# A change to a kernel

A Trainium2 kernel in raw Bass. Each change is traced through the code before it is run; then its result is given, and at the end why.

## The inputs

From the reference program:

~~~python
D_MODEL = 1024
BATCH = 1
SEQ = 256
DEPTH = 2
SC_WIDTH = D_MODEL // 2
SC_KERNEL = 3
MLA_HEADS = 8
MLA_NOPE = 64
MLA_ROPE = 32
MLA_V = 64
MLA_Q_RANK = 384
MLA_KV_RANK = 256
ROPE_BASE = 10000.0
Q_BLOCK = 128
IN_COLS = 3 * SC_WIDTH + MLA_Q_RANK + MLA_KV_RANK + MLA_ROPE
MIX_WIDTH = SC_WIDTH + MLA_HEADS * MLA_V
CONF_KERNEL = 31
CONF_WIDTH = D_MODEL
D_FF = 4 * D_MODEL
N_EVEN = (DEPTH + 1) // 2
N_ODD = DEPTH // 2
EPS = 1e-6
DEPTH_2 = 1
HEAD_DIM = 64
ROPE_THETA = 10000.0
NORM_EPS = 1e-6
NEG_INF = -1e30
DIFF_HEADS = 4
DIFF_V_DIM = 2 * HEAD_DIM
DIFF_WIDTH = DIFF_HEADS * DIFF_V_DIM
NSA_HEADS = 8
NSA_KV_GROUPS = 2
NSA_HEADS_PER_GROUP = NSA_HEADS // NSA_KV_GROUPS
NSA_WIDTH = NSA_HEADS * HEAD_DIM
KV_COLS = NSA_KV_GROUPS * HEAD_DIM
CMP_BLOCK = 32
CMP_STRIDE = 16
CMP_HIDDEN = 4 * HEAD_DIM
SLC_BLOCK = 64
SLC_TOPK = 16
WINDOW = 512
NSA_Q_BLOCK = 64
N_BRANCHES = 3
MIX_WIDTH_2 = DIFF_WIDTH + NSA_WIDTH
_drawn_inputs = setup_inputs
def setup_inputs(seed=0):
    out = dict(first_inputs(seed))
    for name, value in second_inputs(seed + 1).items():
        if name != "x":
            out[name + "_2"] = value
    return out
def setup_inputs(seed=0):
    import zlib
    import numpy as np
    out = dict(_drawn_inputs(seed))
    spreads = {}
    factors = {'even_q_norm': 8.0,
     'even_kv_norm': 7.534,
     'odd_b_pw1': 3.904,
     'odd_ln_b': 4.138,
     'lambda_q1_2': 200.0,
     'lambda_q2_2': 8.0,
     'lambda_k2_2': 8.0,
     'diff_subln_2': 3.244,
     'k_cmp_pos_2': 64.0,
     'v_cmp_pos_2': 4.585,
     'ffn_post_norm_2': 3.014,
     'lambda_k1_2': 8.0,
     'k_cmp_w1_2': 5.223,
     'k_cmp_w2_2': 5.025}
    for name, (base, spread) in spreads.items():
        noise = np.random.default_rng([zlib.crc32(name.encode()), seed]).standard_normal(out[name].shape)
        drawn = base * np.exp(spread * noise) if base else spread * noise
        out[name] = jnp.asarray(drawn.astype(out[name].dtype))
    for name, factor in factors.items():
        out[name] = (out[name] * factor).astype(out[name].dtype)
    return out
~~~

## The kernel

This version passes the check below. Parts that the changes do not touch are left out, as marked.

~~~python
from contextlib import ExitStack
import numpy as np
import concourse.bass as bass
from concourse import mybir
F32 = mybir.dt.float32
F32R = mybir.dt.float32r
BF16 = mybir.dt.bfloat16
I32 = mybir.dt.int32
ALU = mybir.AluOpType
ACT = mybir.ActivationFunctionType
AX = mybir.AxisListType.X
ds = bass.ds
P = 128
T = 256
M = T // P
D = 1024
KD = D // P
EPS = 1e-6
# ... lines 19 to 32 left out
HD = 64
# ... lines 34 to 40 left out
C_ID, C_CAUSAL = 0, 128
# ... lines 42 to 105 left out
FIRST = {}
_n = 0
for _name, _count in STAGES:
    FIRST[_name] = _n
# ... lines 110 to 113 left out
class Steps:
    def __init__(self, eng, sem):
        self.eng, self.sem, self.count, self.turn, self.per = eng, sem, 0, None, 0
    def link(self, ins):
        self.count += 1
        ins.then_inc(self.sem, 1)
        self.eng.wait_ge(self.sem, self.count if self.turn is None else self.turn * self.per + self.count)
    def enter(self, turn, per):
        self.turn, self.per, self.at = turn, per, self.count
# ... lines 123 to 125 left out
        self.turn = None
def two_blocks(nc, a, out):
    with ExitStack() as ctx:
# ... lines 129 to 131 left out
        def S(name):
            if name not in sems:
                sems[name] = ctx.enter_context(nc.semaphore(name))
            return sems[name]
# ... lines 136 to 142 left out
        gain = [sb(f"gain{i}", [P, D]) for i in range(4)]
# ... lines 144 to 146 left out
        st = sb("st", [P, 192])
        arena = sb("arena", [P, 10752])
        ident = cst[:, C_ID:C_ID + P]
        causal = cst[:, C_CAUSAL:C_CAUSAL + P]
        def AR(at, *dims, p=P, p0=0):
            n = int(np.prod(dims))
            v = arena[p0:p0 + p, at:at + n]
            if len(dims) == 2:
                return v.rearrange("p (a b) -> p a b", a=dims[0])
            if len(dims) == 3:
                return v.rearrange("p (a b c) -> p a b c", a=dims[0], b=dims[1])
            if len(dims) == 4:
                return v.rearrange("p (a b c d) -> p a b c d", a=dims[0], b=dims[1], c=dims[2])
            return v
        hb = AR(0, 4, T)
        htmp = AR(1024, 4, T)
        gsum, usum = AR(2048, 2, T), AR(2560, 2, T)
        esum = AR(3072, 2, T)
# ... lines 165 to 180 left out
        taps_w = [AR(4864, D, p=TAPS, p0=p0) for p0 in (0, 64)]
        rawb = AR(5888, 2048)
        sel_raw = AR(7936, 2, P)
        pq = AR(8192, 2, D)
# ... lines 185 to 192 left out
        nqt = [v.rearrange("p (a b d) -> p a b d", a=4, b=3) for v in (
            gain[0][:, 0:768], AR(7168, 768))]
        nqT_swap = gain[3][:, :].rearrange("p (a t) -> p a t", a=4)
# ... lines 196 to 220 left out
        posi = sb("posi", [P, M], I32)
        lamn = sb("lamn", [P, 1])
        mask_id = sb("mask_id", [P, P], BF16)
        mask_neg = sb("mask_neg", [P, P], BF16)
        ssh = st[:, 144:148]
# ... lines 226 to 236 stand in the diff
        first_row_2 = AR(5688, M, P)
        ss = st[:, 0:2]
        rstd = st[:, 2:4]
        mhalf = st[:, 4:12]
        ss4, rs4 = st[:, 12:16], st[:, 16:20]
        mv = st[:, 20:24].rearrange("p (m c) -> p m c", m=2)
        bns = st[:, 24:48].rearrange("p (m h c) -> p m h c", m=2, h=2)
        ss8, rs8 = st[:, 48:56], st[:, 56:64]
        nmx = [st[:, 72 + 4 * i:76 + 4 * i] for i in range(2)]
        rsum = [st[:, 80 + 4 * i:84 + 4 * i] for i in range(2)]
        rinv = [st[:, at:at + 4] for at in (88, 92, 64, 68)]
        subln = st[:, 172:173]
        ln_shift = st[:, 173:174]
        Z_GROUPS = ((0, 1), (1, 1), (2, 2), (4, 2), (6, 2))
        cf = [st[:, 96 + 4 * i:100 + 4 * i] for i in range(2)]
        lam4 = st[:, 106:110]
        cmx = st[:, 112:128]
        crs = st[:, 128:144]
# ... lines 255 to 262 left out
        ps = ctx.enter_context(nc.psum_tensor("ps", [P, 8, 512], F32))
        ACC, UP = 0, 4
        TURN_BANK = (ACC, ACC, ACC, ACC, UP, ACC)
# ... lines 266 to 319 left out
        for c, (n0, n) in enumerate(W2C):
# ... lines 321 to 344 left out
        with nc.Block() as block:
            @block.sync
            def _(sp):
# ... lines 348 to 355 left out
                def load_gain(s, src):
                    if s >= 4:
                        sp.wait_ge(S("gain_used"), max(s, 6) - 3)
                    sp.dma_start(gain[s % 4][:, :], src.partition_broadcast(P)).then_inc(S(f"gain{s % 4}"), 16)
# ... lines 360 to 448 left out
                f0 = FIRST["ffn"]
# ... lines 450 to 454 left out
                with sp.Fori(1, FF_BLOCKS) as i:
                    gate_up(f0 - 1, i, i)
                    load_in_loop(f0 + 1, i, 3, w_down[:, ds((i - 1) * 2, 2), :])
                sp.wait_ge(S("pe_piece"), f0)
# ... lines 459 to 470 left out
            def _(gp):
                me = Steps(gp, S("pool_step"))
                cursor = [0]
                def hi(n):
                    gp.wait_ge(S(f"landed{slot_of(n)}"), landed_at(n))
                    if n >= back(n):
                        gp.wait_ge(S("pe_piece"), n - back(n) + 1)
                    w = width_of(n)
                    gp.tensor_scalar(w_hi[slot_of(n)][:, 0:w], raw[slot_of(n)][:, 0:w], 1.0, 0.0,
                                     ALU.mult, ALU.add).then_inc(S("w_hi"), 1)
                def hi_until(n):
                    while cursor[0] <= min(n, N_PIECES - 1):
                        hi(cursor[0])
                        cursor[0] += 1
# ... lines 485 to 491 left out
                def hi_half(n, j):
# ... lines 493 to 496 left out
                    cursor[0] = n + 1
                gp.memset(mask_id[:, :], 0.0)
                gp.memset(mask_neg[:, :], 0.0).then_inc(S("blank"), 1)
                me.link(gp.memset(mhalf, -0.5))
                squares = [0]
                def row_rsqrt(dst, sums, m, eps=EPS):
                    squares[0] += 2
                    gp.wait_ge(S("ssq"), squares[0])
                    h = sums[:, 2 * m:2 * m + 1]
                    me.link(gp.tensor_scalar(h, h, sums[:, 2 * m + 1:2 * m + 2], eps, ALU.add, ALU.add))
                    gp.tensor_tensor(dst[:, m:m + 1], h, mhalf[:, 0:1], ALU.pow).then_inc(S("rstd"), 1)
                def next_eps(m):
                    squares[0] += 2
                    gp.wait_ge(S("ssq"), squares[0])
                    h, c = ssx[:, 2 * m:2 * m + 1], rs_pre[:, m:m + 1]
                    me.link(gp.tensor_scalar(h, h, ssx[:, 2 * m + 1:2 * m + 2], EPS, ALU.add, ALU.add))
                    me.link(gp.tensor_tensor(h, h, c, ALU.mult))
                    me.link(gp.tensor_tensor(h, h, c, ALU.mult))
                    me.link(gp.tensor_scalar(eps_next[:, m:m + 1], h, h, EPS, ALU.mult, ALU.mult))
                def gains_product(at, g):
                    for q in (g, g + 1):
                        gp.wait_ge(S(f"gain{q % 4}"), 16 * (q // 4 + 1))
                    gp.tensor_tensor(both_gains[at], gain[g % 4][:, :], gain[(g + 1) % 4][:, :], ALU.mult)\
                        .then_inc(S("both_gains"), 1)
                def boundary(s, last):
                    hi_until(last + 1)
                    eps = [eps_next[:, m:m + 1] if s - 1 in SCALE_LATER else EPS for m in range(M)]
# ... lines 524 to 532 stand in the diff
                    row_rsqrt(rs_pre, ssx, 0)
                    gp.wait_ge(S("normed"), all_normed - 2)
                    if s == 4:
                        cursor[0] = last + 3
                        gp.wait_ge(S("w_hi"), cursor[0])
                        hi_until(last + 3)
                        row_rsqrt(rs_post, ssh, 1, eps[1])
                        row_rsqrt(rs_pre, ssx, 1)
                    else:
                        hi_until(last + 2)
                        row_rsqrt(rs_post, ssh, 1, eps[1])
                        row_rsqrt(rs_pre, ssx, 1)
                        cursor[0] = min(last + 4, FIRST["ffn"] + 2) + 1
                        gp.wait_ge(S("w_hi"), cursor[0])
                def first_rsqrt(m):
                    gp.wait_ge(S("first_sq"), 2 * m + 2)
                    h = ssx[:, 2 * m:2 * m + 1]
                    me.link(gp.tensor_scalar(h, h, ssx[:, 2 * m + 1:2 * m + 2], EPS, ALU.add, ALU.add))
                    gp.tensor_tensor(rs_pre[:, m:m + 1], h, mhalf[:, 0:1], ALU.pow).then_inc(S("rstd"), 1)
# ... lines 552 to 557 left out
                means = ssx.rearrange("p (m h) -> p m h", m=M)[:, :, 0].unsqueeze(1).to_broadcast([P, 2, M])
                me.link(gp.tensor_scalar(eps4.rearrange("p (a m) -> p a m", a=2), means, EPS, None, ALU.mult))
                hi_until(FIRST["w_in_tall"] + 2)
                cursor[0] = FIRST["mlp0"]
                gp.wait_ge(S("lat_ssq"), 4)
                me.link(gp.tensor_tensor(ss4, ss4, eps4, ALU.add))
                gp.tensor_tensor(rs4, ss4, mhalf[:, 0:4], ALU.pow).then_inc(S("lat_rstd"), 1)
                gp.wait_ge(S("first_rows"), 1)
                for i, (gate, row) in enumerate(((gate_b, first_row), (gate_c, first_row_2))):
                    gp.wait_ge(S("wide_read"), 2 * i + 2)
                    factor = row.rearrange("p m t -> p (m t)").unsqueeze(1).to_broadcast([P, 4, T])
                    gp.tensor_tensor(gate, gate, factor, ALU.mult).then_inc(S("gate_scaled"), 1)
                    if i == 0:
                        gains_product(0, 1)
                def mlp(n0, s):
# ... lines 573 to 575 left out
                    cursor[0] = n0 + 7
                    gp.wait_ge(S("w_hi"), cursor[0])
# ... lines 578 to 581 left out
                    cursor[0] = n0 + 4 * MLP_BLOCKS
                    boundary(2 * s + 2, n0 + 4 * MLP_BLOCKS - 1)
                gp.wait_ge(S("w_hi"), cursor[0])
                boundary(1, FIRST["mlp0"] - 1)
                mlp(FIRST["mlp0"], 0)
                gp.wait_ge(S("w_hi"), cursor[0])
                hi_until(FIRST["pw2"] + 3)
                for m in range(M):
                    gp.wait_ge(S("ln_stats"), m + 1)
                    me.link(gp.tensor_scalar(ss[:, m:m + 1], mv[:, m, 1:2], EPS, None, ALU.add))
                    gp.tensor_tensor(rstd[:, m:m + 1], ss[:, m:m + 1], mhalf[:, 0:1], ALU.pow)\
                        .then_inc(S("ln_rstd"), 1)
                gp.wait_ge(S("silu"), len(Z_GROUPS))
                gains_product(1, 5)
                boundary(3, FIRST["mlp1"] - 1)
# ... lines 597 to 602 left out
                for par in range(2):
                    ins = gp.tensor_tensor(gate_one[:, par], one.unsqueeze(1).to_broadcast([P, 4, 2, 15]),
                                           gv[:, par, :, :, 0].unsqueeze(3).to_broadcast([P, 4, 2, 15]), ALU.mult)
# ... lines 606 to 615 left out
                for par in range(2):
                    ins = gp.tensor_tensor(pmv[:, par, :, :, 0:15], weighed[:, par],
                                           crv[:, par].unsqueeze(3).to_broadcast([P, 4, 2, 15]), ALU.mult)
                ins.then_inc(S("pcm"), 1)
                gp.wait_ge(S("od"), DH)
                me.link(gp.tensor_scalar(ss8, ss8, 1.0 / P, EPS, ALU.mult, ALU.add))
                me.link(gp.tensor_tensor(rs8, ss8, mhalf, ALU.pow))
# ... lines 623 to 628 stand in the diff
                boundary(5, f0 - 1)
                with gp.Fori(0, FF_BLOCKS - 2) as i:
                    for j in range(3):
                        q = f0 + 3 + j
                        base = landed_at(q)
                        each = 32 if (q - f0 - 2) % 3 < 2 else 16
                        gp.wait_ge(S(f"landed{slot_of(q)}"), i * each + base)
                        gp.wait_ge(S("pe_piece"), i * 3 + (q - FF_RING + 1))
                        gp.sem_inc(S("pool_turn"), 1)
                        gp.tensor_scalar(w_hi[slot_of(q)][:, :], raw[slot_of(q)][:, :], 1.0, 0.0,
# ... lines 639 to 646 stand in the diff
                link = me.link
                tt, stt, tsc = dve.tensor_tensor, dve.scalar_tensor_tensor, dve.tensor_scalar
                cursor = [0]
                def lo(n, turn=0, per=0):
                    w = width_of(n)
                    dve.wait_ge(S("w_hi"), turn * per + n + 1)
                    tt(w_lo[slot_of(n)][:, 0:w], raw[slot_of(n)][:, 0:w],
                       w_hi[slot_of(n)][:, 0:w].bitcast(F32), ALU.subtract).then_inc(S("w_split"), 1)
                def lo_until(n):
                    while cursor[0] <= min(n, N_PIECES - 1):
                        lo(cursor[0])
                        cursor[0] += 1
                def lo_half(n, half):
                    assert cursor[0] == n
# ... lines 661 to 663 left out
                    ins = tt(w_lo[slot_of(n)][:, c], raw[slot_of(n)][:, c], w_hi[slot_of(n)][:, c].bitcast(F32),
# ... lines 665 to 667 left out
                    else:
                        ins.then_inc(S("w_split"), 1)
                        cursor[0] = n + 1
                def piece_done(n, turn=0, per=0):
                    dve.wait_ge(S("pe_piece"), turn * per + n + 1)
                def act_lo(src, k0, n, count, scale=1.0):
                    dve.wait_ge(S("act_hi"), count)
                    dst, high = act_hl[:, k0:k0 + n, T:2 * T], act_hl[:, k0:k0 + n, 0:T].bitcast(F32)
                    if scale == 1.0:
                        tt(dst, src, high, ALU.subtract).then_inc(S("act_lo"), 1)
                    else:
                        stt(dst, src, scale, high, ALU.mult, ALU.subtract).then_inc(S("act_lo"), 1)
# ... lines 680 to 684 left out
                half = (slice(0, 512), slice(512, D))
                def gain_half(m, h):
                    return tt(nrm[:, m, half[h]], tall_out(ACC, m)[:, half[h]], gain[norms[0] % 4][:, half[h]], ALU.mult)
                def post_gain(m, h=None):
                    if m == 0:
                        g = norms[0]
                        dve.wait_ge(S("tile_out"), outs[0] + 1)
                        dve.wait_ge(S(f"gain{g % 4}"), 16 * (g // 4 + 1))
# ... lines 693 to 699 left out
                def pre_tile_1(g):
                    dve.wait_ge(S(f"gain{g % 4}"), 16 * (g // 4 + 1))
                    stt(pre_1, x[:, 1, :], rs_pre[:, 1:2], gain[g % 4][:, :], ALU.mult, ALU.mult).then_inc(S("pre_1"), 1)
                def both_gains_half(at, h):
                    out_1 = tall_out(ACC, 1)[:, half[h]]
                    stt(nrm[:, 1, half[h]], out_1, rs_pre[:, 1:2], both_gains[at][:, half[h]], ALU.mult, ALU.mult)\
                        .then_inc(S("gained_1"), 1)
                def post_half(h):
                    tt(post_1[:, half[h]], tall_out(ACC, 1)[:, half[h]], gain[norms[0] % 4][:, half[h]], ALU.mult)\
                        .then_inc(S("post_1"), 1)
                def add_pre_half(s, h):
                    dve.wait_ge(S("gained_1"), 2 * SCALE_LATER.index(s) + h + 1)
                    stt(nrm[:, 1, half[h]], nrm[:, 1, half[h]], rs_post[:, 1:2], pre_1[:, half[h]], ALU.mult, ALU.add)\
# ... lines 713 to 721 left out
                def pre_tile(m, g):
                    next_rstd()
                    ssqs[0] += 4 if g else 2
                    if m == 0:
                        dve.wait_ge(S(f"gain{g % 4}"), 16 * (g // 4 + 1))
# ... lines 727 to 729 left out
                def post_add_pre(s, m, g):
                    next_rstd()
                    ssqs[0] += 4
                    if m == 0:
                        dve.wait_ge(S(f"gain{g % 4}"), 16 * (g // 4 + 1))
# ... lines 735 to 750 left out
                def boundary_later(s, last):
                    g, at, base = norms[0], SCALE_LATER.index(s), ssqs[0]
                    pre_tile_1(g + 1)
                    lo_until(last + 1)
                    post_gain(0)
                    post_add_pre(s, 0, g + 1)
                    dve.wait_ge(S("both_gains"), at + 1)
                    dve.wait_ge(S("ssq"), base + 3)
                    both_gains_half(at, 0)
                    post_half(0)
                    low_tile(0, TURN_BANK[s])
                    dve.wait_ge(S("ssq"), base + 4)
                    both_gains_half(at, 1)
                    next_rstd()
                    dve.wait_ge(S("pre_1"), at + 1)
                    add_pre_half(s, 0)
                    post_half(1)
                    dve.wait_ge(S("post_1"), 2 * at + 2)
                    add_pre_half(s, 1)
                    low_half(1, TURN_BANK[s], 0)
                    lo_half(last + 2, 0)
                    low_half(1, TURN_BANK[s], 4)
                    lo_half(last + 2, 1)
                    add_post_half(0)
                    add_post_half(1)
                    ssqs[0] = base + 8
                    norms[0] += 2
                    dve.sem_inc(S("gain_used"), 2)
                def boundary(s, last):
                    g = norms[0]
                    lo_until(last + 1)
                    post_gain(0)
                    post_add(0)
                    pre_tile(0, g + 1)
                    post_gain(1, 0)
                    low_tile(0, TURN_BANK[s])
                    post_gain(1, 1)
                    post_add(1)
                    lo_half(last + 2, 0)
                    pre_tile(1, g + 1)
                    if s == 4:
                        lo_half(last + 2, 1)
                    low_tile(1, TURN_BANK[s])
                    if s != 4:
                        lo_half(last + 2, 1)
                    norms[0] += 2
                    dve.sem_inc(S("gain_used"), 2)
# ... lines 798 to 944 left out
                tt(gate_b, gate_b, gate_c, ALU.mult).then_inc(S("ya"), 1)
# ... lines 946 to 1056 left out
                layer_norm(0, 512, D).then_inc(S("normed"), 1)
# ... lines 1058 to 1072 left out
                layer_norm(1, 768, D).then_inc(S("normed_last"), 1)
# ... lines 1074 to 1173 left out
                def compressed_kv():
                    dve.wait_ge(S("cmp_kv"), 1)
                    tsc(kcT, ps[:, ACC + 1, 128:158], 0.5, None, ALU.mult).then_inc(S("kcT"), 1)
                    stt(vsel, ps[:, ACC + 1, 192:256].unsqueeze(1).to_broadcast([P, 8, 64]), 0.5,
                        cst[:, C_BLK:C_BLK + 8].unsqueeze(2).to_broadcast([P, 8, 64]), ALU.mult, ALU.mult)\
                        .then_inc(S("vsel"), 1)
                def compressed_shift():
                    dve.wait_ge(S("cscores"), 1)
                    neg = cst[:, C_CNEG:C_CNEG + 32].rearrange("p (m n) -> p m n", m=2)[:, :, 0:15]
                    for par in range(2):
                        ins = tt(pc[:, par, :, :, 0:15],
                                 ps[:, UP + par, 0:128].rearrange("p (h m n) -> p h m n", h=4, m=2)[:, :, :, 0:15],
                                 neg.unsqueeze(1).to_broadcast([P, 4, 2, 15]), ALU.add)
# ... lines 1187 to 1189 left out
                    tt(pcv, pcv, cmx.unsqueeze(2).to_broadcast([P, 16, 15]), ALU.subtract).then_inc(S("cshift"), 1)
# ... lines 1191 to 1194 left out
                def pair_low_2(p):
                    his[0] += 1
                    act_lo(ps[:, 6 + p % 2, 0:T].unsqueeze(1), 4 + p, 1, his[0])
# ... lines 1198 to 1235 left out
                    dve.wait_ge(S("act_hi"), his[0])
                    stt(act_hl[:, 2 * j:2 * j + 2, T:2 * T], turned(ACC + 2, 2 * j, 2), subln,
                        act_hl[:, 2 * j:2 * j + 2, 0:T].bitcast(F32), ALU.mult, ALU.subtract).then_inc(S("act_lo"), 1)
                lo_until(n + 17)
                pair_low_2(1)
# ... lines 1241 to 1247 stand in the diff
                        dve.wait_ge(S("ff_half"), 2 * i + j + 1)
# ... lines 1249 to 1254 stand in the diff
                def ff_lo(i, dst=hl2):
                    dve.wait_ge(S("ff_hi"), i + 1)
# ... lines 1257 to 1262 stand in the diff
                with dve.Fori(0, FF_BLOCKS - 2) as i:
                    me.enter(i, 1)
                    lo(f0 + 4, i, 3)
                    lo(f0 + 5, i, 3)
                    silu_gate(i + 1)
                    lo(f0 + 6, i, 3)
                    ff_lo(i + 1)
                me.leave(FF_BLOCKS - 2)
                cursor[0] = f0 + 4 + 3 * (FF_BLOCKS - 2)
# ... lines 1272 to 1281 left out
            def _(act):
# ... lines 1283 to 1290 left out
                f(st[:, 171:172], mhalf[:, 0:1], ACT.Square)
# ... lines 1292 to 1294 left out
                def act_high(src, k0, n, scale=1.0):
                    f(act_hl[:, k0:k0 + n, 0:T], src, ACT.Copy, scale=scale).then_inc(S("act_hi"), 1)
                turns, outs = [0], [0]
                def hi(n):
                    act.wait_ge(S(f"landed{slot_of(n)}"), landed_at(n))
                    act.wait_ge(S("pe_piece"), n - back(n) + 1)
                    act.wait_ge(S("w_hi"), n)
                    w = width_of(n)
                    f(w_hi[slot_of(n)][:, 0:w], raw[slot_of(n)][:, 0:w], ACT.Copy).then_inc(S("w_hi"), 1)
                squares = [0]
                def square(m, src, total, at=0):
                    squares[0] += 1
                    f(junk[:, m, at:at + src.shape[1]], src, ACT.Square, scale=1.0 / D ** 0.5, accum_out=total)\
                        .then_inc(S("ssq"), 1)
                def post_square(m, h, last):
# ... lines 1310 to 1312 left out
                    elif m == 0:
                        act.wait_ge(S("gained"), outs[0])
                    elif h == 0:
# ... lines 1316 to 1318 left out
                    square(m, tall_out(ACC, m)[:, 512 * h:512 * h + 512], ssh[:, 2 * m + h:2 * m + h + 1], 512 * h)
                def x_square(m, h):
                    square(m, x[:, m, 512 * h:512 * h + 512], ssx[:, 2 * m + h:2 * m + h + 1], 512 * h)
                def high_tile(m, bank):
                    n = TILE_STEP[m]
                    for k0 in range(0, KD, n):
                        turns[0] += 1
                        act.wait_ge(S("turned"), turns[0])
                        f(act_hl[:, k0:k0 + n, m * P:(m + 1) * P], turned_part(bank, m, k0, n), ACT.Copy)\
# ... lines 1328 to 1332 left out
                def boundary_later(s, last):
                    post_square(0, 0, last)
                    post_square(0, 1, last)
                    post_square(1, 0, last)
                    hi(last + 2)
                    high_tile(0, TURN_BANK[s])
                    post_square(1, 1, last)
# ... lines 1340 to 1346 stand in the diff
                    post_square(0, 0, last)
                    post_square(0, 1, last)
                    x_squares(s, 0)
                    post_square(1, 0, last)
                    if s == 4:
                        hi(last + 2)
                    high_tile(0, TURN_BANK[s])
                    post_square(1, 1, last)
                    if s == 4:
                        hi(last + 4)
                    x_squares(s, 1)
                    high_tile(1, TURN_BANK[s])
                    if s != 4:
                        for n in range(last + 3, min(last + 4, FIRST["ffn"] + 2) + 1):
                            hi(n)
# ... lines 1362 to 1366 left out
                def first_square(m):
                    act.wait_ge(S(f"x_in{m}"), 16)
                    for h in range(2):
                        c = slice(512 * h, 512 * h + 512)
                        f(junk[:, m, c], x[:, m, c], ACT.Square, scale=1.0 / D ** 0.5,
                          accum_out=ssx[:, 2 * m + h:2 * m + h + 1]).then_inc(S("first_sq"), 1)
                def first_high(m, k0):
                    act.wait_ge(S("turned"), 2 * m + k0 // 4 + 1)
                    for k in range(k0, k0 + 4):
                        ins = f(act_hl[:, k, m * P:(m + 1) * P], turned_part(ACC, m, k, 1)[:, 0, :], ACT.Copy,
                                scale=gain_col[:, k:k + 1])
# ... lines 1378 to 1385 left out
                def wide_half(b):
                    piece_done(W_IN_WIDE[b] + 1)
                    for j in range(2):
                        if b:
                            act.wait_ge(S("wide_read"), 2 * b - 1 + j)
                        f(ctmp[:, 2 * j:2 * j + 2, :], ps[:, UP + 2 * j:UP + 2 * j + 2, T:2 * T], ACT.Copy)\
# ... lines 1392 to 1394 left out
                hi(c)
                hi(c + 1)
# ... lines 1397 to 1403 left out
                hi(c + 2)
                piece_done(FIRST["w_in_conv"] - 1)
                for c0, c1, i in ((0, QR, 0), (QR, QR + KVR, 2)):
                    for m in range(M):
                        f(lat[:, m, c0:c1], ps[:, ACC + 2 * m + i // 2, 0:c1 - c0], ACT.Square,
                          scale=1.0 / (c1 - c0) ** 0.5, accum_out=ss4[:, i + m:i + m + 1]).then_inc(S("lat_ssq"), 1)
                spread = ps[:, ACC:ACC + 4, :].rearrange("p (m b) n -> p m b n", m=2)[:, :, 1, 320:320 + P]
                f(first_row, spread, ACT.Copy)
                f(first_row_2, spread, ACT.Square).then_inc(S("first_rows"), 1)
# ... lines 1413 to 1415 left out
                for i, (k, n) in enumerate(((0, 2), (2, 2), (4, 1))):
                    act.wait_ge(S("lat_turned"), i + 1)
                    f(hl2[:, k:k + n, 0:T], turned(ACC, k, n), ACT.Copy).then_inc(S("lat_hi"), 1)
# ... lines 1419 to 1423 left out
                for m in range(M):
                    src = tall_out(ACC, m, NH * QKD).rearrange("p (h d) -> p h d", h=NH)[:, :, 0:NOPE]
                    f(qf[:, m, :, 0:NOPE], src, ACT.Copy).then_inc(S("q_nope"), 1)
# ... lines 1427 to 1430 left out
                f(kf[:, 0, :, 0:NOPE], kv_0[:, :, 0:NOPE], ACT.Copy).then_inc(S("kv_0"), 1)
                def queries_copied(j):
                    act.wait_ge(S("q_turned"), j + 1)
                    f(qT[0:QKD, 2 * j:2 * j + 2, :], ps[0:QKD, ACC + j, :].rearrange("p (h t) -> p h t", h=2),
                      ACT.Copy, scale=float(QKD) ** -0.5).then_inc(S("qT"), 1)
# ... lines 1436 to 1482 left out
                def mlp(n0, s):
# ... lines 1484 to 1494 left out
                    def hidden_hi(i, turn, dst=hl2, js=range(2)):
                        for j in js:
# ... lines 1497 to 1499 left out
                            f(dst[:, 2 * j:2 * j + 2, 0:T], hb[:, 2 * j:2 * j + 2, :], ACT.Copy).then_inc(S("hid_hi"), 1)
# ... lines 1501 to 1510 left out
                    if s == 0:
# ... lines 1512 to 1514 left out
                        f(bias_pw1, rawb[:, 0:1024], ACT.Copy).then_inc(S("bias_hi"), 1)
# ... lines 1516 to 1524 left out
                f(bias_rest, rawb[:, 1024:2048], ACT.Copy).then_inc(S("bias_hi"), 1)
                for b in range(4):
                    piece_done(FIRST["pw1"] + 2 * b + 1)
                    for m in range(M):
                        if b:
                            act.wait_ge(S("u"), 2 * b - 1 + m)
                        f(eg[:, m, :], ps[:, PW_BANKS[b][m], T:2 * T], ACT.Tanh, scale=0.5).then_inc(S("gate_tanh"), 1)
                    for m, half in enumerate((slice(64, P), slice(0, 64))):
                        act.wait_ge(S("u"), 2 * b + m + 1)
                        f(u_mid[half, :], nrm[half, m, T * b:T * b + T], ACT.Copy).then_inc(S("u_mid"), 1)
# ... lines 1535 to 1542 left out
                def z_tanh(g):
# ... lines 1544 to 1546 left out
                    f(eb[:, k0:k0 + kn, :], zb[:, k0:k0 + kn, :], ACT.Tanh, scale=0.5).then_inc(S("z_tanh"), 1)
# ... lines 1548 to 1594 left out
                for m in range(M):
                    f(dv[:, m, :], ps[:, ACC + m, :], ACT.Copy).then_inc(S("dv"), 1)
                hi(n + 13)
                for j in range(4):
                    act.wait_ge(S("dqk_turned"), j + 1)
                    f(dqkT[:, 2 * j:2 * j + 2, :], ps[:, UP + j, :].rearrange("p (h t) -> p h t", h=2), ACT.Copy,
                      scale=HD ** -0.5 if j < 2 else 1.0).then_inc(S("dqkT"), 1)
                hi(n + 14)
                def hidden_out():
                    piece_done(FIRST["cmp"] + 3)
                    f(hpre, ps[0:67, ACC, :].rearrange("p (a n) -> p a n", a=2), ACT.Copy).then_inc(S("hpre"), 1)
                def queries_turned(swap):
                    for j in range(2):
                        act.wait_ge(S("nq_turned"), 2 * swap + j + 1)
                        f((nqT, nqT_swap)[swap][:, 2 * j:2 * j + 2, :], ps[:, ACC + 2 + j, :].rearrange("p (h t) -> p h t", h=2), ACT.Copy,
                          scale=HD ** -0.5).then_inc(S("nqT"), 1)
                def diff_out(u):
                    act.wait_ge(S("att_out"), u + 1)
                    scale = [rinv[u % 4][:, 2 * m:2 * m + 1] for m in range(M)]
# ... lines 1614 to 1631 left out
                def probs_turned(u):
# ... lines 1633 to 1635 left out
                    elif 2 <= u < DH + 2:
                        act.wait_ge(S("att_out"), u - 1)
                    if u < DH:
                        f(pt2[u % 2][:, 0, :], ps[:, UP + 2, 0:384], ACT.Copy).then_inc(S("att_pT"), 1)
                    else:
                        f(pt2[(u - DH) % 4], ps[:, 4:6, 0:384], ACT.Copy).then_inc(S("att_pT"), 1)
                exponentials(0)
                hi(n + 15)
                exponentials(1)
                probs_turned(0)
                hi(n + 16)
                hi(n + 17)
# ... lines 1648 to 1653 left out
                f(hid_th, ps[:, ACC + 1, 0:120], ACT.Tanh, scale=0.5).then_inc(S("hid_tanh"), 1)
# ... lines 1655 to 1682 left out
                    act_high(turned(ACC + 2, 2 * j, 2), 2 * j, 2, subln)
                probs_turned(DH + 6)
                hi(n + 18)
                pair_out(DH + 1, "att_out", 7, 5)
                probs_turned(DH + 7)
# ... lines 1688 to 1695 stand in the diff
                            act.wait_ge(S("front_out"), 2 * MLP_BLOCKS + i + 1)
                        else:
                            piece_done(f0 + 1 if turn is None else f0 + 3, 0 if turn is None else turn, 3)
                        if turn is not None:
# ... lines 1700 to 1709 stand in the diff
                gate_half(0, None)
                ff_hi(0)
                with act.Fori(0, FF_BLOCKS - 2) as i:
                    gate_half(i + 1, i)
                    piece_done(f0 + 4, i, 3)
# ... lines 1715 to 1721 left out
            def _(pe):
                def mm(o, l, r, start, stop):
                    return pe.matmul(o, l, r, start=start, stop=stop, skip_group_check=True)
                def turn(o, src):
                    return pe.transpose(o, src, ident[0:src.shape[0], 0:src.shape[0]])
                def keep_warm(bank, n):
                    for _ in range(n):
                        mm(ps[:, bank, :], mask_id[:, :], mask_neg[:, :].unsqueeze(1).to_broadcast([P, 4, P]), True, True)
# ... lines 1730 to 1735 left out
                def wide(n, bank, lhs_k0, moving, first, last, k, cols, turn_=0, per=0, read=None, out=False):
# ... lines 1737 to 1739 left out
                    for c0 in range(0, cols // P, 2):
                        if read:
                            pe.wait_ge(S(read[0]), read[1 + c0 // 2])
                        for part in range(2):
                            if c0 == 0:
                                pe.wait_ge(S("w_hi" if part == 0 else "w_split"), turn_ * per + n + 1)
                            for c in (c0, c0 + 1):
                                s = slice(c * P, (c + 1) * P)
                                for kk in range(k):
                                    act_k = moving[:, lhs_k0 + kk, :]
                                    if part == 0:
                                        mm(ps[:, bank + c, 0:width], wh[:, kk, s], act_k, first and kk == 0, False)
                                    else:
                                        ins = mm(ps[:, bank + c, 0:width // 2], wl[:, kk, s], act_k[:, 0:width // 2],
# ... lines 1754 to 1757 left out
                def tall(n, bank, lhs, lhs_k0, first, last, k, cols, turn_=0, per=0, tiles=range(M), free=True, half=None, apart=2, split=512, low_last=False, k_waits=None):
# ... lines 1759 to 1764 left out
                    for parts in ((0, 2), (1,)) if low_last else ((0, 1, 2),):
                        if parts == (1,):
                            arrived(n, turn_, per)
                        for kk in range(k):
                            if k_waits:
                                need_lows(k_waits[kk])
                            for m in tiles:
                                h = lhs[:, lhs_k0 + kk, m * P:(m + 1) * P]
                                l = lhs[:, lhs_k0 + kk, T + m * P:T + (m + 1) * P]
                                for part in parts:
                                    lt, w = ((h, wh), (h, wl), (l, wh))[part]
                                    for j, c0 in enumerate(range(0, cols, split)):
                                        if half is not None and j != half:
                                            continue
                                        c1 = min(cols, c0 + split)
                                        ins = mm(ps[:, bank + apart * m + j, 0:c1 - c0], lt, w[:, kk, c0:c1],
# ... lines 1781 to 1784 left out
                def tall_by_tile(n, lhs, first=False, waits=None, turn_bank=None):
# ... lines 1786 to 1790 left out
                    for h in range(2):
                        for j, (src, k0) in enumerate(lhs):
                            if h == 1 and j == len(lhs) - 1 and turn_bank is not None:
                                turn_m(turn_bank, 0)
# ... lines 1795 to 1804 left out
                    ins.then_inc(S("turned"), 1)
                def turn_m(bank, m):
                    for j in range(2):
                        turn_half(bank, m, j)
                def tile_lows(m, k):
# ... lines 1810 to 1816 stand in the diff
                            for kk in range(4):
                                ins = mm(ps[:, UP + c, toks], wl[:, kk, c * P:(c + 1) * P],
# ... lines 1819 to 1839 stand in the diff
                        low_part(n, slice(0, T), (c,))
                        ins = low_part(n + 1, slice(0, T), (c,))
                        if c == 3:
                            ins.then_inc(S("pe_piece"), 2)
                        if out and c == 1:
                            ins.then_inc(S("front_out"), 1)
                def turn_normed():
                    for k in range(KD):
                        for m in range(M):
                            if k == 0:
                                keep_warm(SPEC + 1, 10 if m == 0 else 4)
                            if m == 0:
                                pe.wait_ge(S("normed"), normed[0] + k // 4 + 1)
                            elif k < 6:
# ... lines 1854 to 1856 left out
                            if m == 1 and k in (4, 6):
                                for b in (range(3) if k == 4 else (3,)):
                                    mm(ps[:, ACC + b, :], sel[:, b % 2, :], bias_pw2, True, False)
# ... lines 1860 to 1867 left out
                keep_warm(UP + 3, 10)
# ... lines 1869 to 1871 left out
                for m in range(M):
# ... lines 1873 to 1877 left out
                    keep_warm(UP + 3, 3)
# ... lines 1879 to 1882 left out
                for h in range(2):
                    wh, wl = pv_hl(w_hi, n + h), pv_hl(w_lo, n + h)
                    for kk in range(4):
                        k = 4 * h + kk
                        pe.wait_ge(S("front_hi" if kk < 2 else "w_hi"), h + 1)
                        for m in range(M):
                            need_lows(lows[0] + 2 * h + m + 1)
                            for c in range(4):
                                mm(by_tile(ps[:, UP + c, :], m), wh[:, kk, c * P:(c + 1) * P],
# ... lines 1892 to 1895 left out
                    for c in range(4):
                        for kk in range(4):
                            ins = mm(ps[:, UP + c, 0:T], wl[:, kk, c * P:(c + 1) * P], act_hl[:, 4 * h + kk, 0:T],
# ... lines 1899 to 1942 left out
                def head_scores(h):
# ... lines 1944 to 1947 left out
                    for m in range(M):
                        ins = mm(ps[:, h % 2, m * T:(m + 1) * T], qT[0:QKD, h, m * P:(m + 1) * P], kT1[0:QKD, h, :],
# ... lines 1950 to 1962 left out
                def probs_times_v(p):
# ... lines 1964 to 1968 left out
                    for k in range(M):
                        for j in range(2):
                            h = 2 * p + j
                            ins = mm(ps[64 * j:64 * j + 64, 4 + p % 2, 0:T], v1[:, k, h, :], probT[h % 4][:, k, :],
# ... lines 1973 to 2002 left out
                need_lows(lows[0] + 1)
                tall(FIRST["w_out"], ACC, act_hl, 0, True, False, 2, 1024, low_last=True)
                probs_times_v(NH // 2 - 1)
                tall_by_tile(FIRST["w_out"] + 1, [(act_hl, 2), (act_hl, 4), (act_hl, 6)],
                             waits=[("act_lo", lows[0] + 4), None, ("act_lo", lows[0] + 6)], turn_bank=TURN_BANK[1])
# ... lines 2008 to 2014 stand in the diff
                        for h in range(2):
                            wide(n + h, UP, 4 * h, act_hl, h == 0, h == 1, 4, 512, i if turn_ is None else turn_, per,
                                 read=free if h == 0 else None, out=h == 1)
                    def down(n, i, per, first):
                        for h in range(2):
# ... lines 2020 to 2032 left out
                    tall_by_tile(n0 + 4 * last + 1, [(hl2, 2), (act_hl, 0), (act_hl, 2)],
                                 waits=[None, ("hid_lo", done + 1), ("hid_lo", done + 2)],
                                 turn_bank=TURN_BANK[2 * s + 2])
                mlp(FIRST["mlp0"], 0)
                def pw_bias(b):
                    for m in range(M):
                        mm(ps[:, PW_BANKS[b][m], :], sel[:, b // 2, :], bias_pw1[:, 512 * (b % 2):512 * (b % 2) + 512],
                           b > 0, False)
                def pw_part(n, h, m, bank, parts, by_lows=False, first=False):
                    wh, wl = pv_hl(w_hi, n), pv_hl(w_lo, n)
                    for kk in range(4):
# ... lines 2044 to 2047 left out
                        for lt, w in [((high, wh), (low, wh), (high, wl))[i] for i in parts]:
                            ins = mm(ps[:, bank, :], lt, w[:, kk, :], first, h == 1 and kk == 3)
# ... lines 2050 to 2057 left out
                def filter_of(j):
                    for h in range(2):
                        ins = mm(ps[:, FILTER[j] + h, :], taps_t[h][:, j, :], taps_w[h][:, 512 * h:512 * h + 512], True, True)
                    ins.then_inc(S("pq"), 1)
                def forward(b):
# ... lines 2063 to 2067 left out
                    for blk in range(BLOCKS):
# ... lines 2069 to 2071 left out
                        ins = mm(ps[:, SPEC + blk // 2, T * (blk % 2):T * (blk % 2) + T], fwd_t[:, blk, :], src,
# ... lines 2073 to 2135 left out
                tall_by_tile(FIRST["pw2"] + 1, [(act_hl, 2), (act_hl, 4), (act_hl, 6)],
                             waits=[("act_lo", lows[0] + j) for j in (3, 4, 5)], turn_bank=TURN_BANK[3])
# ... lines 2138 to 2384 left out
                tall_by_tile(FIRST["w_out_2"] + 1, [(act_hl, 2), (act_hl, 4), (act_hl, 6)],
                             waits=[None, None, ("act_lo", lows[0])], turn_bank=TURN_BANK[5])
                f0 = FIRST["ffn"]
                def gate_up(n, i, per):
                    free = ("ff_sum", 2 * i + 1, 2 * i + 2)
# ... lines 2390 to 2397 stand in the diff
                    gate_up(f0 + 2, i, 3)
                    pe.wait_ge(S("ff_lo"), i + 1)
                    tall(f0 + 4, ACC, hl2, 0, False, False, 2, 1024, i, 3)
                gate_up(f0 + 2, FF_BLOCKS - 2, 3)
                pe.wait_ge(S("ff_lo"), FF_BLOCKS - 1)
# ... lines 2403 to 2413 left out
def kernel(**inputs):
# ... lines 2415 to 2423 left out
    result = nc.dram_tensor("result", (1, T, D), _mybir.dt.float32, kind="ExternalOutput").ap()
# ... lines 2425 to 2427 left out
~~~

## The check

Each version is built for the chip and then run in the instruction-level simulator with its race detector on. The run must end, and the outputs must be finite and agree with the reference within bounds. A version can fail by a data race, a semaphore race, a deadlock, NaN or inf, wrong values, a read of memory that it has not written, or a refusal by the build. The simulator fills memory that was never written with NaN and refuses most reads of bytes that still belong to an earlier tile.

## Change 1, to the kernel above

~~~diff
--- before.py
+++ after.py
@@ -226,11 +226,12 @@
         ssx = st[:, 160:164]
         rs_post, rs_pre = st[:, 150:152], st[:, 152:154]
         eps_next = st[:, 168:170]
-        SCALE_LATER = (1, 3)
+        SCALE_LATER = (1, 3, 5)
         junk = AR(0, M, D)
         gain_rows = AR(2048, P, p=KD)
         post_1, pre_1 = AR(4608, D), AR(7176, D)
-        both_gains = (gain[0][:, :], AR(8200, D))
+        both_gains = (gain[0][:, :], AR(8200, D), AR(8192, D))
+        factor, factor_row = st[:, 188:190], AR(3584, T)
         gain_col = st[:, 176:176 + KD]
         eps4 = st[:, 184:188]
         first_row = AR(5432, M, P)
@@ -524,9 +525,12 @@
                     row_rsqrt(rs_post, ssh, 0, eps[0])
                     if s in SCALE_LATER:
                         row_rsqrt(rs_post, ssh, 1, eps[1])
-                        next_eps(0)
-                        next_eps(1)
-                        cursor[0] = last + 5
+                        for m in range(M):
+                            next_eps(m)
+                            if s == 5:
+                                gp.tensor_tensor(factor[:, m:m + 1], ssx[:, 2 * m:2 * m + 1], mhalf[:, 0:1], ALU.pow)\
+                                    .then_inc(S("factor"), 1)
+                        cursor[0] = last + (4 if s == 5 else 5)
                         gp.wait_ge(S("w_hi"), cursor[0])
                         return
                     all_normed = 4 * s + (2 if s >= 3 else 0)
@@ -623,6 +627,7 @@
                 for i in range(8):
                     ins = gp.tensor_scalar(od[:, i, :], od[:, i, :], rs8[:, i:i + 1], None, ALU.mult)
                 ins.then_inc(S("o_normed"), 1)
+                gains_product(2, 9)
                 cursor[0] = FIRST["w_out_2"] + 4
                 gp.wait_ge(S("w_hi"), cursor[0])
                 f0 = FIRST["ffn"]
@@ -639,8 +644,8 @@
                                          ALU.mult, ALU.add).then_inc(S("w_hi"), 1)
                 cursor[0] = f0 + 3 * (FF_BLOCKS - 1)
                 hi_until(N_PIECES)
-                row_rsqrt(rs_post, ssh, 0)
-                row_rsqrt(rs_post, ssh, 1)
+                for m in range(M):
+                    row_rsqrt(rs_post, ssh, m, eps_next[:, m:m + 1])
             @block.vector
             def _(dve):
                 me = Steps(dve, S("dve_step"))
@@ -1241,7 +1246,7 @@
                 pair_low_2(2)
                 lo_until(n + 19)
                 pair_low_2(3)
-                boundary(5, FIRST["ffn"] - 1)
+                boundary_later(5, FIRST["ffn"] - 1)
                 f0 = FIRST["ffn"]
                 def silu_gate(i):
                     for j in range(2):
@@ -1249,6 +1254,10 @@
                         dst = (gsum, usum)[j]
                         tt(dst, ps[:, UP + 2 * j:UP + 2 * j + 2, 0:T], htmp[:, 2 * j:2 * j + 2, :], ALU.add)\
                             .then_inc(S("ff_sum"), 1)
+                        if j == 0:
+                            dve.wait_ge(S("ff_sum"), 2 * i + 1)
+                            tt(esum, gsum, factor_row.unsqueeze(1).to_broadcast([P, 2, T]), ALU.mult)\
+                                .then_inc(S("ff_arg"), 1)
                     dve.wait_ge(S("ff_tanh"), i + 1)
                     link(stt(gsum, esum, 1.0, gsum, ALU.add, ALU.mult))
                     tt(hb[:, 0:2, :], gsum, usum, ALU.mult).then_inc(S("ff_hidden"), 1)
@@ -1257,6 +1266,7 @@
                     stt(dst[:, 0:2, T:2 * T], hb[:, 0:2, :], 0.5, dst[:, 0:2, 0:T].bitcast(F32), ALU.mult, ALU.subtract)\
                         .then_inc(S("ff_lo"), 1)
                 lo_until(f0 + 2)
+                dve.wait_ge(S("factor_row"), 1)
                 silu_gate(0)
                 lo_until(f0 + 3)
                 ff_lo(0)
@@ -1340,7 +1350,8 @@
                     x_squares(s, 0)
                     high_tile(1, TURN_BANK[s])
                     hi(last + 3)
-                    hi(last + 4)
+                    if s < 5:
+                        hi(last + 4)
                     x_squares(s, 1)
                     act.wait_ge(S("ssq"), squares[0])
                 def boundary(s, last):
@@ -1688,8 +1699,10 @@
                 pair_out(DH + 2, "att_out", 6, 6)
                 hi(n + 19)
                 pair_out(DH + 3, "att_out", 7, 7)
-                boundary(5, FIRST["ffn"] - 1)
+                boundary_later(5, FIRST["ffn"] - 1)
                 f0 = FIRST["ffn"]
+                act.wait_ge(S("spread"), 1)
+                f(factor_row, ps[:, ACC, 0:T], ACT.Copy).then_inc(S("factor_row"), 1)
                 def gate_half(i, turn):
                     for j in range(2):
                         if j == 0:
@@ -1700,10 +1713,8 @@
                             act.wait_ge(S("ff_sum"), 2 * i - 1 + j)
                         f(htmp[:, 2 * j:2 * j + 2, :], ps[:, UP + 2 * j:UP + 2 * j + 2, T:2 * T], ACT.Copy)\
                             .then_inc(S("ff_half"), 1)
-                    act.wait_ge(S("ff_sum"), 2 * i + 1)
-                    if turn is not None:
-                        act.wait_ge(S("ff_hidden"), i)
-                    f(esum, gsum, ACT.Tanh, scale=0.5).then_inc(S("ff_tanh"), 1)
+                    act.wait_ge(S("ff_arg"), i + 1)
+                    f(esum, esum, ACT.Tanh, scale=0.5).then_inc(S("ff_tanh"), 1)
                 def ff_hi(i, dst=hl2):
                     act.wait_ge(S("ff_hidden"), i + 1)
                     f(dst[:, 0:2, 0:T], hb[:, 0:2, :], ACT.Copy, scale=0.5).then_inc(S("ff_hi"), 1)
@@ -1810,7 +1821,12 @@
                     need_lows(lows[0] + sum(KD // n for n in TILE_STEP[:m]) + k // TILE_STEP[m] + 1)
                 def by_tile(v, m):
                     return v.rearrange("p (a t) -> p a t", a=2)[:, :, m * P:(m + 1) * P]
-                def wide_by_tile(n, turn_bank, out=False, halves_between=False):
+                def spread_factor():
+                    for m in range(M):
+                        pe.wait_ge(S("factor"), m + 1)
+                        ins = mm(ps[:, ACC, m * P:(m + 1) * P], factor[:, m:m + 1].to_broadcast([P, P]), ident, True, True)
+                    ins.then_inc(S("spread"), 1)
+                def wide_by_tile(n, turn_bank, out=False, factor_behind=False):
                     def low_part(piece_, toks, cs):
                         h, wl = piece_ - n, pv_hl(w_lo, piece_)
                         for c in cs:
@@ -1819,21 +1835,20 @@
                                          act_hl[:, 4 * h + kk, toks], False, h == 1 and kk == 3)
                         return ins
                     for m in range(M):
-                        if m == 1 and halves_between:
+                        if m == 1:
                             turn_half(turn_bank, 1, 1)
-                        elif m == 1:
-                            turn_m(turn_bank, 1)
-                            keep_warm(turn_bank, 4)
                         for h in range(2):
                             pe.wait_ge(S("w_hi"), n + h + 1)
                             wh = pv_hl(w_hi, n + h)
                             for kk in range(4):
-                                if halves_between and (m, h, kk) == (0, 1, 2):
+                                if (m, h, kk) == (0, 1, 2):
                                     turn_half(turn_bank, 1, 0)
                                 tile_lows(m, 4 * h + kk)
                                 for c in range(4):
                                     ins = mm(by_tile(ps[:, UP + c, :], m), wh[:, kk, c * P:(c + 1) * P],
                                              by_tile(act_hl[:, 4 * h + kk, :], m), m == 0 and h == 0 and kk == 0, False)
+                    if factor_behind:
+                        spread_factor()
                     arrived(n)
                     arrived(n + 1)
                     for c in range(4):
@@ -2008,7 +2023,7 @@
                 lows[0] += 6
                 def mlp(n0, s):
                     blocks = MLP_BLOCKS * s
-                    wide_by_tile(n0, ACC, out=True, halves_between=True)
+                    wide_by_tile(n0, ACC, out=True)
                     lows[0] += TILE_LOWS
                     def up(n, i, per, turn_=None):
                         free = ("up_read", 2 * blocks + 2 * i + 1, 2 * blocks + 2 * i + 2)
@@ -2390,8 +2405,9 @@
                     for h in range(2):
                         wide(n + h, UP, 4 * h, act_hl, h == 0, h == 1, 4, 512, i, per,
                              read=free if h == 0 else None, out=h == 1)
-                wide_by_tile(f0, ACC, out=True)
+                wide_by_tile(f0, ACC, out=True, factor_behind=True)
                 gate_up(f0 + 2, 0, 0)
+                pe.wait_ge(S("factor_row"), 1)
                 pe.wait_ge(S("ff_lo"), 1)
                 tall(f0 + 4, ACC, hl2, 0, True, False, 2, 1024)
                 with pe.Fori(1, FF_BLOCKS - 2) as i:
~~~

### Trace

1. The hunks, in order:
   - Setup: `SCALE_LATER` gains 5. `both_gains` gains `AR(8192, D)`. New `factor` is st 188:190 and new `factor_row` is `AR(3584, T)`.
   - Pool boundary: the later branch interleaves `next_eps(m)` with a `factor` power for s == 5, and the cursor becomes last+4.
   - Pool: `gains_product(2, 9)` is added after `o_normed`.
   - Pool end: the final `row_rsqrt` uses `eps_next`.
   - DVE: `boundary_later(5, ...)`; `silu_gate` writes `esum = gsum * factor_row` with `ff_arg`; a wait on `factor_row` precedes `silu_gate(0)`.
   - ACT: `boundary_later(5, ...)` with `hi(last + 4)` only for s < 5; `factor_row` copied from PSUM bank ACC; tanh runs in place on `esum`, and the waits on `ff_sum` and `ff_hidden` before it go.
   - PE: `spread_factor` into bank ACC; `wide_by_tile` loses the `halves_between` parameter; a `factor_row` wait is added before `tall(f0 + 4, ACC, ...)`.

2. Arithmetic. `next_eps` forms h = (sum + EPS)·c² in `ssx[:, 2m]`, and then `eps_next` = h·h·EPS. With the scale deferred, gate and up are each sqrt(h) times too large. `factor` = h^-0.5 restores only the tanh argument, and `hb` still holds gsum·usum, which is h times too large. The down product's mean square is then h² too large, which matches EPS·h² in the last `row_rsqrt`. The algebra closes.

3. `factor` on Pool. Does the power read h before the product lands? Each write of h goes through `me.link`, which increments `pool_step` and waits for it, so h is settled. `mhalf` is written by a linked memset at the start. st 188:190 lies past `eps4` (184:188) and inside the 192 columns of `st`.

4. Piece counts for s = 5, last = f0-1. Pool does `hi_until(last + 1)`, piece f0. ACT does `hi(last + 2)` and `hi(last + 3)`, pieces f0+1 and f0+2. Pool's cursor is last+4 = f0+3, so it waits for `w_hi` >= f0+3, and its loop starts at q = f0+3. On DVE, `lo_half(last + 2, ...)` does f0+1 and `lo_until(f0 + 2)` the next. The counts agree.

5. Gain slots. Gains 9 and 10 sit in slots 1 and 2, each the third load there, so the waits are `gain1` >= 48 and `gain2` >= 48. Gain 10's load needs `gain_used` >= 7, met by the end of boundary 4, which precedes `gains_product(2, 9)`. Pool's wait is satisfiable as far as the printed lines go; the order of the sync queue's loads is left out.

6. Where is `both_gains[2]`? `AR(8192, D)` covers columns 8192 to 9215. The neighbour in the same line group is `post_1, pre_1 = AR(4608, D), AR(7176, D)`, so `pre_1` covers 7176 to 8199. The earlier product, `AR(8200, D)`, starts exactly after `pre_1`. The new one starts 8 columns earlier: columns 8192 to 8199 are both the first 8 of `both_gains[2]` and the last 8 (1016 to 1023) of `pre_1`, on all 128 partitions.

7. Are both live at once in boundary 5? Pool writes `both_gains[2]` in `gains_product(2, 9)`, signalling `both_gains`. DVE writes `pre_1` in `pre_tile_1(g + 1)`, the first act of `boundary_later`. DVE reads the product in `both_gains_half(at, 0)` and `pre_1` in `add_pre_half`. Both lifetimes cover the stretch between, so the overlap is real.

8. Is the pair of writes ordered? `pre_tile_1` waits only on `gain{g % 4}`, a DMA semaphore. The matching `dve.wait_ge(S("both_gains"), at + 1)`, here 3, stands later, after `post_gain(0)` and `post_add_pre`. Could an earlier Pool signal do it? After `o_normed`, Pool issues the product and then waits on `w_hi`; its only increment at that point is `both_gains`. DVE's preceding lines, `lo_until(n + 19)` and `pair_low_2(3)`, wait on `w_hi` counts that ACT's `hi(n + 19)` supplies and on `act_hi` from ACT. ACT reaches these through PE's `att_out`. `o_normed` is raised by the instruction before the product, so a chain through it orders nothing after it. Later Pool signals, `hi_until(last + 1)` and `rstd`, reach DVE after `pre_tile_1`. The Trainium skill says engines run in parallel and synchronise only by semaphores. No printed edge orders the two writes.

9. What would the values be? If Pool writes first, DVE's 8 columns replace product columns 0 to 7, and `both_gains_half(2, 0)` multiplies tile 1's output there by `pre_1` data. If DVE writes first, `add_pre_half(5, 1)` adds product values in columns 1016 to 1023. Either order gives finite but wrong data for tokens 128 to 255.

10. `esum` and `factor_row`. `esum` spans 3072 to 3583 and `factor_row` 3584 to 3839, disjoint. DVE waits for `ff_sum` >= 2i+1 before reading gsum: 1, 3, 5 for trips 0, 1, 2, and increment 2i+2 comes from its own later instruction, which the wait counts correctly. ACT's tanh waits `ff_arg` >= i+1, and DVE's stt waits `ff_tanh` >= i+1. The next trip's write of `esum` follows the linked stt, so the dropped `ff_hidden` wait is replaced.

11. `spread_factor` writes bank ACC after the tile loop. `tile_lows` for m = 1 has by then waited for the lows, which follow the ACT and DVE reads of the turned data in ACC. PE then waits for `factor_row` before `tall` writes ACC, so ACT's read is ordered. The operands are fp32 SBUF tensors with PSUM output, which is legal. This place closes.

12. Weighing: the new ordering in the feed-forward loop holds; the eight shared columns do not. An unordered write by Pool and DVE to columns 8192 to 8199 exists on every schedule, and a race detector meets it when `pre_tile_1` writes, before any output is compared. Wrong values would be the second outcome if the detector judged the pair ordered by a hidden line. The forecast is a data race in boundary 5.

Verdict before the run: it fails with a data race (chance of passing: 5 in 100).

### Result

The version was refused by the build.

~~~text
AssertionError: tensor_tensor free size mismatch: AP[0] has 256 elements per partition, AP[1] has 1 elements per partition
  line 2441, in kernel: two_blocks(nc, aps, result)
  line 471, in two_blocks: @block.gpsimd
  line 634, in _: boundary(5, f0 - 1)
  line 531, in boundary: gp.tensor_tensor(factor[:, m:m + 1], ssx[:, 2 * m:2 * m + 1], mhalf[:, 0:1], ALU.pow)\
~~~

## Trying a fix

The message reports 256 elements in AP[0] against 1 in AP[1] of the new power. Pool's block already assigns `factor = row.rearrange(...)...to_broadcast([P, 4, T])`. `boundary` is nested there, so `factor` means that local. At s == 5 it still holds the last gate row; `factor[:, m:m + 1]` is [P, 1, 256], while `ssx` gives one column. The change's new setup name collided with it. The repair must let Pool reach st 188:190; renaming the old local needs two lines and leaves PE's use alone. A second fault, found in steps 6 to 9, remains: `both_gains[2]` shares columns 8192 to 8199 with `pre_1`. Boundary 5 alone needs another `pre_1`, at 7168 to 8191; moving the product to 8200 would likely meet a neighbour at 9216.

~~~diff
--- before.py
+++ after.py
@@ -230,5 +230,5 @@
         junk = AR(0, M, D)
         gain_rows = AR(2048, P, p=KD)
-        post_1, pre_1 = AR(4608, D), AR(7176, D)
+        post_1, pre_1 = AR(4608, D), (AR(7176, D), AR(7176, D), AR(7168, D))
         both_gains = (gain[0][:, :], AR(8200, D), AR(8192, D))
         factor, factor_row = st[:, 188:190], AR(3584, T)
@@ -570,6 +570,6 @@
                 for i, (gate, row) in enumerate(((gate_b, first_row), (gate_c, first_row_2))):
                     gp.wait_ge(S("wide_read"), 2 * i + 2)
-                    factor = row.rearrange("p m t -> p (m t)").unsqueeze(1).to_broadcast([P, 4, T])
-                    gp.tensor_tensor(gate, gate, factor, ALU.mult).then_inc(S("gate_scaled"), 1)
+                    row_all = row.rearrange("p m t -> p (m t)").unsqueeze(1).to_broadcast([P, 4, T])
+                    gp.tensor_tensor(gate, gate, row_all, ALU.mult).then_inc(S("gate_scaled"), 1)
                     if i == 0:
                         gains_product(0, 1)
@@ -705,5 +705,5 @@
                 def pre_tile_1(g):
                     dve.wait_ge(S(f"gain{g % 4}"), 16 * (g // 4 + 1))
-                    stt(pre_1, x[:, 1, :], rs_pre[:, 1:2], gain[g % 4][:, :], ALU.mult, ALU.mult).then_inc(S("pre_1"), 1)
+                    stt(pre_1[g // 4], x[:, 1, :], rs_pre[:, 1:2], gain[g % 4][:, :], ALU.mult, ALU.mult).then_inc(S("pre_1"), 1)
                 def both_gains_half(at, h):
                     out_1 = tall_out(ACC, 1)[:, half[h]]
@@ -715,5 +715,6 @@
                 def add_pre_half(s, h):
                     dve.wait_ge(S("gained_1"), 2 * SCALE_LATER.index(s) + h + 1)
-                    stt(nrm[:, 1, half[h]], nrm[:, 1, half[h]], rs_post[:, 1:2], pre_1[:, half[h]], ALU.mult, ALU.add)\
+                    stt(nrm[:, 1, half[h]], nrm[:, 1, half[h]], rs_post[:, 1:2],
+                        pre_1[SCALE_LATER.index(s)][:, half[h]], ALU.mult, ALU.add)\
                         .then_inc(S("normed"), 1)
                 def add_post_half(h):
~~~

With the local renamed, both operands of the power are one column wide. In boundary 5 `pre_tile_1` gets g = 10, hence index 2, and the reader uses the same index; 7168 to 8191 ends where the product starts. Boundaries 1 and 3 keep their addresses. The risks are a left-out use of `pre_1`, a left-out tensor over 7168 to 7175 or over the product, and a race in the untested deferred boundary or feed-forward loop. Chance of passing: 62 in 100.

The patched version passed the check.

The run confirms the two patches together, not on a chip. The rename cures the fault for the check, and Pool's power now writes the columns that PE reads. The new `pre_1` was not run alone, so neither its need nor the race is proven. That 8200 "would likely meet a neighbour at 9216" is a guess at left-out lines. No part of the change is given up, and no wait is added.

## Why change 1 failed

The deciding rule is Python's: a name assigned anywhere in a function, and not declared `nonlocal` or `global` there, is local to all of it. Functions nested in it that do not bind the name themselves read that local, not the name of the same spelling further out. The build's assertion adds that a `tensor_tensor` has equal free sizes. Before the change `two_blocks` had no printed `factor`, and `boundary` never read the name, so the gate loop's binding harmed nothing.

On a chip. The build refuses this version, so no program exists and nothing reaches a chip.

The trace in hindsight. Step 3 went wrong. It took `factor` to be "st 188:190" inside the Pool function and checked only the settling of h, the write of `mhalf` and the position of the columns. It did not ask which binding `boundary` sees, though the unchanged gate loop is printed in the same function.

Step 12 ranked a detector finding first; the build stopped before any program existed. Step 11 called the `spread_factor` operands fp32, yet the dtype of `st` and `cst` is not printed.

Steps 6 to 8 hold on the printed lines: the two tensors share 8 columns, and no printed edge orders their writers. Whether the detector would report it was not run. The patched version does not have the overlap, since its `pre_1` for boundary 5 ends at 8191.

To carry over. When a change adds a name in an outer function and uses it in nested engine functions, search each of those functions for an assignment to the same name, and check operand shapes against the binding that is live at the call.
